# A change to a kernel

A Trainium2 kernel in raw Bass. Each change is traced through the code before it is run; then its result is given, and at the end why.

## The inputs

From the reference program:

~~~python
D_MODEL = 1024
BATCH = 1
SEQ = 512
DEPTH = 1
CHUNK = 64
Q_BLOCK = 128
EPS = 1e-6
NEG_INF = -1e30
N_ATTN_HEADS = 8
HEAD_DIM = D_MODEL // (2 * N_ATTN_HEADS)
V_HEAD_DIM = 2 * HEAD_DIM
QK_WIDTH = N_ATTN_HEADS * 2 * HEAD_DIM
ATTN_WIDTH = N_ATTN_HEADS * V_HEAD_DIM
D_RNN = (5 * D_MODEL) // 4
RNN_BLOCK = 64
N_RNN_BLOCKS = D_RNN // RNN_BLOCK
CONV_WIDTH = 4
RG_C = 8.0
N_BRANCH = 2
IN_SPLITS = (QK_WIDTH, 2 * QK_WIDTH, 2 * QK_WIDTH + ATTN_WIDTH,
             2 * QK_WIDTH + ATTN_WIDTH + D_RNN, 2 * QK_WIDTH + ATTN_WIDTH + 2 * D_RNN)
IN_COLS = 2 * QK_WIDTH + ATTN_WIDTH + 2 * D_RNN + N_BRANCH * D_MODEL
PEER_HEADS = 8
PEER_N_KEYS = 128
PEER_N_EXPERTS = PEER_N_KEYS ** 2
PEER_QDIM = 256
PEER_HALF = PEER_QDIM // 2
PEER_TOPK = 16
PEER_BLOCK = 128
MEM_LEN = 256
HEAD_DIM_2 = 64
ATTN_WIDTH_2 = D_MODEL // 2
N_Q_HEADS = ATTN_WIDTH_2 // HEAD_DIM_2
N_KV_HEADS = N_Q_HEADS // 4
Q_PER_KV = N_Q_HEADS // N_KV_HEADS
WINDOW = 128
BLOCK = 128
def setup_inputs(seed=0):
    out = dict(first_inputs(seed))
    for name, value in second_inputs(seed + 1).items():
        if name != "x":
            out[name + "_2"] = value
    return out
def setup_inputs(seed=0):
    import zlib
    import numpy as np
    out = dict(_drawn_inputs(seed))
    spreads = {}
    factors = {'b_gate': 4.836,
     'q_norm_g': 3.118,
     'k_norm_g': 2.879,
     'lambda_k2': 5.692,
     'subln_g': 2.781,
     'b_rg_a': 8.0,
     'b_rg_x': 8.0,
     'g_ffn1_2': 2.948,
     'g_mix_2': 3.229,
     'g_q_2': 8.0,
     'g_k_2': 8.0,
     'sinks_2': 200.0,
     'b_dw_2': 17.972,
     'g_conv_ln_2': 17.658,
     'b_conv_ln_2': 44.163,
     'g_mem_2': 8.0,
     'g_mq_2': 8.0,
     'g_mk_2': 8.0,
     'g_ffn2_2': 3.291}
    for name, (base, spread) in spreads.items():
        noise = np.random.default_rng([zlib.crc32(name.encode()), seed]).standard_normal(out[name].shape)
        drawn = base * np.exp(spread * noise) if base else spread * noise
        out[name] = jnp.asarray(drawn.astype(out[name].dtype))
    for name, factor in factors.items():
        out[name] = (out[name] * factor).astype(out[name].dtype)
    return out
~~~

## The kernel

This version passes the check below. Parts that the changes do not touch are left out, as marked.

~~~python
from contextlib import ExitStack
import concourse.bass as bass
from concourse import mybir
F32 = mybir.dt.float32
F32R = mybir.dt.float32r
BF16 = mybir.dt.bfloat16
U32 = mybir.dt.uint32
I32 = mybir.dt.int32
ALU = mybir.AluOpType
ACT = mybir.ActivationFunctionType
AX_X = mybir.AxisListType.X
T = 512
TD = 448
D = 1024
EPS = 1e-6
LAM_INIT = 0.2
INV_FREQ = [1.0, 0.1939227432012558, 0.03760603070259094, 0.007292664609849453,
            0.0014142135623842478, 0.00027424818836152554, 5.3182957344688475e-05,
            1.0313385246263351e-05]
PCOLS = {}
def _cols():
    at = 0
    for name, n in (("norm1_g", 8), ("b_gate", 16), ("q_norm_g", 1), ("k_norm_g", 1), ("subln_g", 1),
                    ("conv_w", 40), ("conv_b", 10), ("b_rg_a", 10), ("b_rg_x", 10), ("rg_lambda", 10),
                    ("norm2_g", 8), ("g_ffn1_2", 8), ("g_mix_2", 8), ("g_q_2", 1), ("g_k_2", 1),
                    ("sinks_2", 8), ("w_dw_2", 62), ("b_dw_2", 2), ("g_conv_ln_2", 2),
                    ("b_conv_ln_2", 2), ("g_mem_2", 8), ("g_mq_2", 1), ("g_mk_2", 1), ("g_ffn2_2", 8)):
        PCOLS[name] = at
        at += n
    return at
NP = _cols()
C_ID, C_ONE, C_BLK, C_IOTA, C_PERM, C_MASK2, C_MASK1, C_INVF, C_EPS, C_EPS2, C_HPI, C_TOK, NC_ = (
    0, 128, 256, 384, 512, 640, 896, 960, 961, 962, 963, 964, 968)
FG = [(0, 8), (8, 8), (16, 6)]
EARLY = 0
def unit_order():
# ... lines 37 to 62 left out
    for g in range(16):
        for half in range(2):
            u += [("pv", (g * 2 + half) * 4 + p, 1024) for p in range(4)]
    for f in ("1", "2"):
        if f == "2":
# ... lines 68 to 79 left out
    def __init__(self, sem, step=1):
        self.sem, self.step, self.n, self.at = sem, step, 0, {}
    def up(self, *names):
        self.n += self.step
        for name in names:
            self.at[name] = self.n
        return self.sem
class Blank:
    def then_inc(self, sem, n):
        return self
class Count:
    def one(self, *a, **k):
        return Blank()
# ... lines 93 to 95 left out
class Waits:
    def __init__(self, eng, units):
        self.eng, self.seen, self.units, self.j = eng, {}, units, 0
    def wait_ge(self, signal, name):
        counting = not self.eng
        v = name if isinstance(name, int) else signal.at.get(name, 0) if counting else signal.at[name]
        if v > self.seen.get(id(signal), 0) and not counting:
            self.seen[id(signal)] = v
            self.eng.wait_ge(signal.sem, v)
    def unit(self, name, i):
        j = self.j
        assert self.units[j][:2] == (name, i), (self.units[j], name, i)
        self.j += 1
        return j
def f(ap):
    return ap.bitcast(F32)
# ... lines 112 to 169 left out
def peer_order():
    out, s = [], 0
    def u(n):
        nonlocal s
        for _ in range(min(n, 1024 - s)):
            out.append(("u", s))
            s += 1
# ... lines 177 to 179 left out
    out.append(("sk", 0, 1))
    for n, step in enumerate((("top", 0, 0), ("top", 0, 1), ("cand", 0), ("best", 0), ("pick", 0, 0), ("pick", 0, 1), ("share", 0))):
        out.append(step + ((0, 2),))
        u((4, 4, 8, 8, 4, 4, 8)[n])
    for h in range(8):
# ... lines 185 to 197 left out
        for c in range(2):
            out.append(("pick", h, c, bs))
            u(8)
        out.append(("share", h, bs))
# ... lines 202 to 220 left out
def mixer_unit(step, late=False):
    what, at = step[0], 1 if late else 0
    if what in ("v2", "u0", "ug0"):
        return "w_in2", {"v2": 5, "u0": 6, "ug0": 8}[what], 1024
    if what == "proj" and step[2] == at:
        x = step[1]
        return "w_in2", {"u1": 7, "ug1": 9}[x] if x in ("u1", "ug1") else IN2[x[1]], 1024
    if what == "taps" and step[2] == at:
        return "w_dwd", step[1], 1024 if step[1] < 3 else 896
    if what == "early" and step[2] == at:
        return "w_out2", step[1], 1024
    return None
# ... lines 233 to 235 left out
    before = {0: "kt", 1: ("qt", 0), 4: "ug0"}
    past, turn = {"scores": -1, "taps": 0}, [0]
    def take(x):
        free = [b for b in (0, 1, 4) if b not in held]
        if not free:
            return False
        b = min(free, key=lambda z: ((0, 1, 4).index(z) - turn[0]) % 3)
        turn[0] = (0, 1, 4).index(b) + 1
        held.add(b)
        bank[x] = (b, before[b])
        before[b] = x
        return True
    def done(x):
        held.discard(bank[x][0])
# ... lines 250 to 346 left out
    def tap():
        step = next(taps, None)
        if step:
            out.append(step)
    side, beside, late = fill(), chain(), []
    def more():
        next(side, None)
        next(beside, None)
# ... lines 355 to 390 left out
def build(nc, a, out):
    with ExitStack() as ctx:
        signals = []
        def signal(name, step=1):
            signals.append(Signal(ctx.enter_context(nc.semaphore(name)), step))
            return signals[-1]
        base = 16512
        pos = [base]
        def at(name, cols, dt, offset=None, size=4):
            off = pos[0] if offset is None else offset
            t = nc.alloc_sbuf_tensor_at(name, [128, cols], dt, offset=off)
            if offset is None:
                pos[0] += (cols * size + 31) // 32 * 32
            return t, off
        NRAW, NW = 5, 5
        raw_t, _ = at("raw", NRAW * 1024, F32)
        whl_t, _ = at("whl", NW * 2048, F32R)
        X_t, _ = at("X", 4096, F32)
        H_t, h_off = at("H", 8192, F32R)
        GA_t, _ = at("GA", 8192, F32, offset=h_off)
        S_t, s_off = at("S", 16384, F32R)
        ST_t, _ = at("ST", 16384, F32, offset=s_off)
        scr_t, scr_off = at("scr", 10 * 512, F32)
        scr_r, _ = at("scr_r", 10 * 512, F32R, offset=scr_off)
        pad_t, pad_off = at("pad", 2 * 544, F32)
        pad_r, _ = at("pad_r", 2 * 544, F32R, offset=pad_off)
        place_t, _ = at("place", 512, I32, offset=pad_off)
        cst_t, _ = at("cst", NC_, F32)
        prm_t, _ = at("prm", NP, F32)
        cos_t, _ = at("rope", 1024, F32)
        idb_t, _ = at("idb", 128, BF16, size=2)
        m2b_t, _ = at("m2b", 256, BF16, size=2)
        m1b_t, _ = at("m1b", 64, BF16, size=2)
        sm_t, _ = at("sm", 256, F32)
        su_t, _ = at("su", 256, U32)
        assert pos[0] <= nc.sbuf_usable_end
        pb = ctx.enter_context(nc.psum_tensor("pb", [128, 4096], F32))
        bank = [pb[:, 512 * i:512 * i + 512] for i in range(8)]
        gd = nc.dram_tensor("gd", [128, 128, 512], F32).ap()
        ad = nc.dram_tensor("ad", [128, 128, 512], F32).ap()
        gates = nc.dram_tensor("gates", [16, 128, 512], F32).ap()
        def cst(c, n):
            return cst_t[:, c:c + n]
        def prm(name, i=0, n=1):
            return prm_t[:, PCOLS[name] + i:PCOLS[name] + i + n]
        ident, ones, blk, iota = cst(C_ID, 128), cst(C_ONE, 128), cst(C_BLK, 128), cst(C_IOTA, 128)
        perm, invf, eps, eps2, hpi = cst(C_PERM, 128), cst(C_INVF, 1), cst(C_EPS, 1), cst(C_EPS2, 1), cst(C_HPI, 1)
        def cut(ap, n, w=512):
            return [ap[:, w * k:w * k + w] for k in range(n)]
        X = cut(X_t, 8)
        Hh, Hl = cut(H_t, 8), cut(H_t[:, 4096:8192], 8)
        scr = cut(scr_t, 10)
        pad = cut(pad_t, 2, 544)
        ST = ST_t[:, :]
        units = unit_order()
        unit_at = {u[:2]: j for j, u in enumerate(units)}
        def region(o, n):
            return S_t[:, o:o + n]
        def regionf(o, n):
            return ST_t[:, o:o + n]
        def raw(j):
            return raw_t[:, j % NRAW * 1024:j % NRAW * 1024 + units[j][2]]
        def whi(j, o=0, n=None):
            return whl_t[:, j % NW * 2048 + o:j % NW * 2048 + o + (n or units[j][2])]
        def wlo(j, o=0, n=None):
            return whi(j, 1024 + o, n or units[j][2])
        prod, act, dve, pool = signal("pe_products"), signal("act_results"), signal("dve_results"), signal("pool_results")
        w_hi, w_lo = signal("weight_high_parts"), signal("weight_low_parts")
        w_in = [signal(f"weights_landed{i}", 16) for i in range(NRAW)]
        x_in = [signal(f"x_landed{i}", 16) for i in range(4)]
        cst_in, prm_in, lam_in = signal("constants_landed", 16), signal("parameters_landed", 16), signal("lambdas_landed", 16)
        pos_in, mem_in = signal("positions_landed", 16), [signal(f"memory_landed{i}", 16) for i in range(4)]
        gate_out = [signal(f"gate_stored{i}", 16) for i in range(3)]
        gate_in = [signal(f"gate_landed{i}", 16) for i in range(4)]
        spilled = [signal(f"acts_stored{i}", 16) for i in range(3)]
        zeroed = signal("table_of_weights_cleared", 16)
        put_in = [signal(f"shares_added{i}", 16) for i in range(3)]
        tail_in, picked = signal("last_tokens_lists_landed", 16), signal("last_tokens_acts_landed", 16)
        row_in = [signal(f"rows_of_second_table_landed{i}", 16) for i in range(4)]
        gd_in = [signal(f"first_weights_landed{i}", 16) for i in range(4)]
        g_out = [signal(f"shares_stored{i}", 16) for i in range(2)]
        ga_in = [signal(f"acts_and_weights_landed{i}", 16) for i in range(4)]
        x_out = signal("result_stored", 16)
        rh, rl = cut(S_t, 10), cut(S_t[:, 5120:10240], 10)
        rhf, rlf = cut(ST_t, 10), cut(ST_t[:, 5120:10240], 10)
        cvh, cvl = cut(S_t[:, 10240:12288], 4), cut(S_t[:, 12288:14336], 4)
        sum_sq, one_sq = pad[0][:, 32:544], pad[1][:, 32:544]
        neglam = sm_t[:, 5:6]
        sq = [sm_t[:, 16 + 10 * i:26 + 10 * i] for i in range(6)]
        nsp = sq[4]
        oh, ol, ohf, olf = cut(S_t, 8), cut(S_t[:, 4096:8192], 8), cut(ST_t, 8), cut(ST_t[:, 4096:8192], 8)
        qk = [cut(S_t[:, 8192 + 2048 * i:10240 + 2048 * i], 4) for i in range(2)]
        qkf = [cut(ST_t[:, 8192 + 2048 * i:10240 + 2048 * i], 4) for i in range(2)]
        vv = [cut(S_t[:, 12288 + 1024 * i:13312 + 1024 * i], 2) for i in range(2)]
        vvf = [cut(ST_t[:, 12288 + 1024 * i:13312 + 1024 * i], 2) for i in range(2)]
        dts = [cut(S_t[:, 14336 + 1024 * i:15360 + 1024 * i], 2) for i in range(2)]
        tbank, obank = bank[6], bank[7]
        small = [sm_t[:, 128 + 32 * i:160 + 32 * i] for i in range(4)]
        gh, gl, first_q = oh, ol, (sum_sq, one_sq)
        o_root = [scr[8]] * 7 + [scr[7]]
        mh, ml = cut(S_t[:, 8192:12288], 8), cut(S_t[:, 12288:16384], 8)
        qh, ql = [region(15360, 512), region(14336, 512)], [region(15872, 512), region(14848, 512)]
        vals = sm_t[:, 0:128].rearrange("p (c b k) -> p c b k", c=2, b=4)
        idxf = sm_t[:, 128:256].rearrange("p (c b k) -> p c b k", c=2, b=4)
        idxu = su_t[:, 0:128].rearrange("p (c b k) -> p c b k", c=2, b=4)
        posu, pt = su_t[:, 128:192], su_t[:, 192:256]
        I1, I2, TS = scr[0], scr[1], scr[2]
        I1v, I2v, TSv = (z.rearrange("p (b h k) -> p b h k", b=4, h=8) for z in (I1, I2, TS))
        pq_bank, sk_bank = (2, 6), (3, 7)
        tok = cst(C_TOK, 4).unsqueeze(2).to_broadcast([128, 4, 16])
        place = place_t[:, :].rearrange("p (b h k) -> p b h k", b=4, h=8)
        over = ST[:, 3456:3840]
        I1t, I2t, TSt = cut(over, 3, 128)
        share_t, act_t, sel, tail_w = (sm_t[:, 64 * i:64 * i + 64] for i in range(4))
        picks, expert = su_t[:, 0:64], su_t[:, 64:128]
        place_u = place_t[:, :].bitcast(U32).rearrange("p (b h k) -> p b h k", b=4, h=8)
        tail_sum = scr_t[:, 0:1024]
        tail_row = [scr_t[:, 1024 * i + 1024:1024 * i + 2048] for i in range(4)]
        a_rows = ad.rearrange("i p t -> (i p t)").unsqueeze(1)
        stage = [ST[:, 3840 + 4096 * i:7936 + 4096 * i].rearrange("p (i t) -> p i t", i=128) for i in range(2)]
        hot1, hot2 = scr[3:7], cut(ST[:, 12032:14080], 4)
        gbank = [4, 5, 2, 3]
        g_rows = gd.rearrange("i p t -> (i p t)").unsqueeze(1)
        g_clear = gd.rearrange("i p t -> (i p t)").rearrange("(z p f) -> z p f", z=32, p=128)
        def share_of(h):
            return ST_t[:, 3264 + 64 * (h % 2):3328 + 64 * (h % 2)]
        def ga(p):
            o = (ST_t[:, 8192:16384] if p < 4 else GA_t)[:, 2048 * (p % 4):2048 * (p % 4) + 2048]
            return o[:, 0:2 * TD], o[:, 1024:1024 + 2 * TD]
        def dense(d, p):
            return d[2 * p:2 * p + 2, :, 0:TD].rearrange("i p t -> p i t")
        wac = [(region(8192 * i, 4096), region(8192 * i + 4096, 4096)) for i in range(2)]
        def hid(i):
            i %= 16
            return region(1024 * i, 512), region(1024 * i + 512, 512)
        def down_bank(gi, m):
            return 4 + (8 * (gi - 1) + m) % 3
        nh, nl = cut(S_t[:, 6144:8192], 8, 256), cut(S_t[:, 14336:16384], 8, 256)
        yh, yl, yhf, ylf = cut(S_t, 8), cut(S_t[:, 4096:8192], 8), cut(ST_t, 8), cut(ST_t[:, 4096:8192], 8)
        kh, kl, vh, vl = cut(S_t[:, 8192:10240], 4)
        khf, klf, vhf, vlf = cut(ST_t[:, 8192:10240], 4)
# ... lines 532 to 539 left out
        def wide(x):
            return x.rearrange("p (c k) -> p c k", c=2)
# ... lines 542 to 549 left out
        def mix_row(n):
            return n // 4 if n < 16 else n // 4 + 2
        def mix_from(n):
            i, b = n // 4, n % 4
            if i > 3:
                return 0, 256, 0
            return (0 if b else 128), 257, 128 * (b - 1)
# ... lines 557 to 569 left out
        def tensor(eng, e):
            q = Waits(eng, units)
            def triple(o, lh, ll, h, l, start, stop):
                e.matmul(o, lh, h, start=start, stop=False, skip_group_check=True)
                e.matmul(o, lh, l, start=False, stop=False, skip_group_check=True)
                return e.matmul(o, ll, h, start=False, stop=stop, skip_group_check=True)
            def linear(j, o, hh, hl, ready, done, ks=range(8), kk=8, n=T, start=True, stop=True):
                q.wait_ge(w_lo, j + 1)
                for k in ks:
                    q.wait_ge(dve, ready[k])
                    c = slice(128 * k, 128 * k + 128)
                    last = triple(o[:, 0:n], whi(j)[:, c], wlo(j)[:, c], hh[k], hl[k],
                                  start and k == 0, stop and k == kk - 1)
                if k == kk - 1:
                    last.then_inc(prod.up(("w", j), done), 1)
            def two(j, outs, hh, hl, ready, done, tag=None):
                for k in range(8):
                    if k == 4 and tag:
                        sum_of(tag)
                    q.wait_ge(dve, ready[k])
                    c = slice(128 * k, 128 * k + 128)
                    for i in range(2):
                        q.wait_ge(w_lo, j + i + 1)
                        last = triple(outs[i], whi(j + i)[:, c], wlo(j + i)[:, c], hh[k], hl[k], k == 0, k == 7)
                        if k == 7:
                            last.then_inc(prod.up(("w", j + i), done[i]), 1)
            def sum_of(tag):
                q.wait_ge(pool, ("sq", tag))
                e.matmul(bank[7], ones, sum_sq, start=True, stop=True, skip_group_check=True).then_inc(
                    prod.up(("sums", tag)), 1)
            def sums(tag, sq, b, lhs=ones):
                for k, s in enumerate(sq):
                    q.wait_ge(act, ("sq", tag, k))
                    last = e.matmul(b, lhs, s, start=k == 0, stop=k == len(sq) - 1, skip_group_check=True)
                last.then_inc(prod.up(("sums", tag)), 1)
            h1 = [("h", "1", k) for k in range(8)]
            def gates_of_rnn(m):
                j = q.unit("w_in", 52 + m)
                q.wait_ge(act, ("r_sig", m - 2) if m > 1 else 0)
                linear(j, bank[4 + 2 * (m % 2)], Hh, Hl, h1, ("rgate", m))
            def first_half(m):
                j = q.unit("w_brr", 2 * m)
                q.wait_ge(act if m < 4 else dve, [("xr_raw", 8), ("xr_raw", 9), ("gelu", 8), ("gelu", 9)][m] if m < 4 else ("m", m - 4))
                linear(j, bank[m % 4], rh[0:5], rl[0:5], [("rnn", c) for c in range(5)], ("brr1", m), range(5), 5, stop=False)
# ... lines 614 to 787 left out
            def experts():
# ... lines 789 to 843 left out
                for g in range(16):
                    w = wac[g % 2]
                    for half in range(2):
                        for p in range(4):
                            j = q.unit("pv", (2 * g + half) * 4 + p)
                            q.wait_ge(w_lo, j + 1)
                            q.wait_ge(dve, ("wact", g, p))
                            for i in range(2):
                                for d in range(4):
                                    m = 4 * half + d
                                    if p == 0 and i == 0:
                                        if g:
# ... lines 856 to 863 left out
                                    if (g, p, i) == (15, 3, 1):
                                        q.wait_ge(dve, ("tail", 63))
                                        last = e.matmul(bank[m][:, TD:T], tail_sum[:, 128 * m:128 * m + 128], sel, start=True,
                                                        stop=True, skip_group_check=True)
# ... lines 868 to 908 left out
                def memory(c):
                    j = q.unit("w_mkv", c)
                    linear(j, bank[2 + c], nh, nl, hm, ("mem", c), n=256)
# ... lines 912 to 919 left out
                def empty(x):
                    b, before = mixbank[x]
                    if before:
                        q.wait_ge(*mixed_out(before))
                    return bank[b]
# ... lines 925 to 1078 left out
        def scalar(eng, e):
            q, hi_done, logs = Waits(eng, units), [0], [False]
            def table(func, own=False):
                if func == ACT.Ln or (func == ACT.Exp and not own):
                    if not logs[0]:
                        e.preload_act_table_set("natural_log_exp_and_others")
                    logs[0] = True
                elif func != ACT.Square:
                    logs[0] = False
            def run(func, o, x, own=False, **kw):
                table(func, own)
                return e.activation(o, x, func, **kw)
            def copy(o, x):
                return e.activation(o, x, ACT.Copy)
            def split(upto):
                while hi_done[0] < min(upto, len(units)):
                    j = hi_done[0]
                    q.wait_ge(w_in[j % NRAW], 16 * (j // NRAW + 1))
                    q.wait_ge(prod, ("w", j - NW) if j >= NW else 0)
                    copy(whi(j), raw(j)).then_inc(w_hi.up(), 1)
                    hi_done[0] += 1
            def weights(name, i):
                split(q.unit(name, i) + NW - 1)
            def root(name, src, r, width, sum_of, gain=1.0, bias=None):
                ln, rs = name
                q.wait_ge(prod, sum_of)
                run(ACT.Ln, r, src, scale=gain / width, bias=eps if bias is None else bias).then_inc(act.up(ln), 1)
                q.wait_ge(act, act.n)
                run(ACT.Exp, r, r, scale=-0.5).then_inc(act.up(rs), 1)
            def gained(tag, k, ready, gain, hi):
                q.wait_ge(dve, ready)
                e.activation(hi[k], X[k], ACT.Copy, scale=prm(gain, k)).then_inc(act.up(("ghi", tag, k)), 1)
            def norm(tag, sq, r, b, hi, mid=lambda: None, free=()):
                mid()
                root((("ln", tag), ("rstd", tag)), b, r, D, ("sums", tag))
                for k in range(8):
                    for signal_, name in free:
                        q.wait_ge(signal_, name)
                    q.wait_ge(dve, ("scaled", tag, k))
                    copy(hi[k], sq[k]).then_inc(act.up(("hhi", tag, k)), 1)
            def gates_of_rnn(m):
                weights("w_in", 52 + m)
                q.wait_ge(prod, ("rgate", m))
                if m > 1:
                    q.wait_ge(gate_out[m % 2], ("gate", m - 2))
                run(ACT.Sigmoid, scr[6 + m % 2], bank[4 + 2 * (m % 2)], bias=prm("b_gate", 8 + m)).then_inc(
                    act.up(("rgate", m)), 1)
# ... lines 1126 to 1150 left out
            def rnn_high(pair):
                for c in pair:
                    q.wait_ge(dve, ("rnn_out", c))
                    copy(rh[c], rlf[c]).then_inc(act.up(("rnn_hi", c)), 1)
# ... lines 1155 to 1298 left out
            def experts():
# ... lines 1300 to 1340 left out
                for g in range(16):
                    for half in range(2):
                        for p in range(4):
                            weights("pv", (2 * g + half) * 4 + p)
                            if half == 0 and g < 15:
                                acts(g + 1, (p,))
                            elif half and g == 15:
                                gained("3", p, ("pv", 15, p), "g_ffn1_2", Hh)
                for k in range(4, 8):
                    gained("3", k, ("pv", 15, k), "g_ffn1_2", Hh)
            def acts(g, ps=range(4)):
                for p in ps:
                    n = 4 * g + p
                    q.wait_ge(dve, ("weighed", n))
                    if g > 1:
                        q.wait_ge(prod, ("pv", g - 2, 7))
                    elif g == 1:
                        q.wait_ge(dve, ("wact", 0, 3))
                    copy(wac[g % 2][0][:, 1024 * p:1024 * p + 2 * TD], ga(n)[1]).then_inc(act.up(("wact_hi", n)), 1)
# ... lines 1360 to 1382 left out
            def before_mixer():
                q.wait_ge(dve, "angle")
                cs, sn = cos_t[:, 0:512], cos_t[:, 512:1024]
                run(ACT.Sin, sn, scr[1]).then_inc(act.up("sin"), 1)
                q.wait_ge(dve, "abs_angle")
                run(ACT.Sin, cs, scr[3], scale=-1.0, bias=hpi).then_inc(act.up("cos"), 1)
                for _ in range(9):
                    yield
                norm("m", mem_s, scr[8][:, 0:256], bank[7][:, 0:256], nh,
                     free=[(prod, ("down", "3", 2, 7))])
            def mixer():
                def memory():
                    for c in range(3):
                        weights("w_mkv", c)
# ... lines 1397 to 1523 left out
        def vector(eng, e):
            q, lo_done = Waits(eng, units), [0]
            def then(inst, *names):
                inst.then_inc(dve.up(*names), 1)
                q.wait_ge(dve, dve.n)
            def tt(o, x, y, op):
                return e.tensor_tensor(o, x, y, op)
            def ts(o, x, s1, op0, s2=None, op1=None):
                if op1 is None:
                    return e.tensor_scalar(o, x, s1, None, op0)
                return e.tensor_scalar(o, x, s1, s2, op0, op1)
            def stt(o, x, s, y, op0, op1):
                return e.scalar_tensor_tensor(out=o, in0=x, scalar=s, in1=y, op0=op0, op1=op1)
            def split(upto):
                while lo_done[0] < min(upto, len(units)):
                    j = lo_done[0]
                    q.wait_ge(w_hi, j + 1)
                    tt(wlo(j), raw(j), f(whi(j)), ALU.subtract).then_inc(w_lo.up(), 1)
                    lo_done[0] += 1
            def weights(name, i):
                split(q.unit(name, i) + NW - 1)
            def gained(tag, k, gain, hi, lo, done):
                q.wait_ge(act, ("ghi", tag, k))
                stt(lo[k], X[k], prm(gain, k), f(hi[k]), ALU.mult, ALU.subtract).then_inc(dve.up(done), 1)
            def norm(tag, xs, gains, sq, r, hi, lo, mid=lambda: None):
                mid()
                for k in range(9):
                    if k < 8:
                        q.wait_ge(act, ("rstd", tag))
                        stt(sq[k], xs[k], gains[k], r, ALU.mult, ALU.mult).then_inc(dve.up(("scaled", tag, k)), 1)
                    if k:
                        q.wait_ge(act, ("hhi", tag, k - 1))
                        tt(lo[k - 1], sq[k - 1], f(hi[k - 1]), ALU.subtract).then_inc(dve.up(("h", tag, k - 1)), 1)
            def gains(name):
                return [prm(name, k) for k in range(8)]
# ... lines 1559 to 1617 left out
            def rnn_low(pair):
                for c in pair:
                    q.wait_ge(act, ("rnn_hi", c))
                    tt(rl[c], rlf[c], f(rh[c]), ALU.subtract).then_inc(dve.up(("rnn", c)), 1)
# ... lines 1622 to 1670 left out
            def scaled_o(heads):
                for o in heads:
                    q.wait_ge(act, ("o_r", o))
                    stt(olf[o], olf[o], prm("subln_g"), o_root[o], ALU.mult, ALU.mult).then_inc(dve.up(("o_scaled", o)), 1)
                    q.wait_ge(act, ("o_hi", o))
                    tt(ol[o], olf[o], f(oh[o]), ALU.subtract).then_inc(dve.up(("o", o)), 1)
            def largest(n, banks, keys, sink=None):
                mx, nm = small[n % 4][:, 0:2], small[n % 4][:, 4:6]
                e.tensor_reduce(mx[:, 0:1], banks[0][:, 0:keys], AX_X, ALU.max)
                then(e.tensor_reduce(mx[:, 1:2], banks[1][:, 0:keys], AX_X, ALU.max))
                if sink is None:
                    ts(nm, mx, -0.125, ALU.mult).then_inc(dve.up(("max", n)), 1)
                else:
                    then(stt(mx, mx, 0.125, sink, ALU.mult, ALU.max))
                    ts(nm, mx, -1.0, ALU.mult).then_inc(dve.up(("mmax", n)), 1)
# ... lines 1686 to 1751 left out
            def best16(v, ix, x, spare, *names):
                then(e.max(v[:, 0:8], x))
                then(e.max_index(ix[:, 0:8], v[:, 0:8], x))
                then(e.match_replace(spare, v[:, 0:8], x, -3.0e38))
                then(e.max(v[:, 8:16], spare))
                then(e.max_index(ix[:, 8:16], v[:, 8:16], spare), *names)
            def experts():
                norm("2", X, gains("norm2_g"), scr, scr[8], Hh, Hl)
                q.wait_ge(prod, ("out", 7))
                for step in choice:
# ... lines 1762 to 1802 left out
                                   ST[:, 1024 + 256 * b:1280 + 256 * b])
                    elif what == "best":
                        h, (b0, b1) = step[1:]
                        for b in range((b0 + b1) // 2, b1):
                            best16(TSv[:, b, h, :], posu[:, 16 * b:16 * b + 16], ST[:, 256 * b:256 * b + 256],
                                   ST[:, 1024 + 256 * b:1280 + 256 * b])
                        soft, top = share_of(h).rearrange("p (b k) -> p b k", b=4)[:, b0:b1], TSv[:, b0:b1, h, :]
                        tt(soft, top, top[:, :, 0:1].to_broadcast([128, b1 - b0, 16]), ALU.subtract).then_inc(
                            dve.up(("shifted", h, b0)), 1)
                    elif what == "pick":
                        h, c, (b0, b1) = step[1:]
                        s, n = slice(16 * b0, 16 * b1), 16 * (b1 - b0)
                        it = iota[:, 0:16].unsqueeze(1).to_broadcast([128, n, 16])
                        if c == 0:
                            then(ts(pt[:, s], posu[:, s], 4, ALU.logical_shift_right))
                        else:
                            then(ts(pt[:, s], posu[:, s], 15, ALU.bitwise_and))
                        then(e.tensor_copy(pf2[:, s], pt[:, s]))
                        then(tt(eq3[:, s, :], it, pf2[:, s].unsqueeze(2).to_broadcast([128, n, 16]), ALU.is_equal))
                        for b in range(b0, b1):
                            then(tt(eq[:, b], eq[:, b], idxf[:, c, b, :].unsqueeze(1).to_broadcast([128, 16, 16]), ALU.mult))
                        then(e.tensor_reduce((I1v, I2v)[c][:, b0:b1, h, :], eq[:, b0:b1], AX_X, ALU.add))
                    elif what == "share":
                        h, (b0, b1) = step[1:]
                        top, soft = TSv[:, b0:b1, h, :], share_of(h).rearrange("p (b k) -> p b k", b=4)[:, b0:b1]
                        total, at_ = sm_t[:, b0:b1], ST[:, 3392:3456].rearrange("p (b k) -> p b k", b=4)[:, b0:b1]
                        then(stt(at_, I1v[:, b0:b1, h, :], 128.0, I2v[:, b0:b1, h, :], ALU.mult, ALU.add))
                        then(stt(at_, at_, 512.0, tok[:, b0:b1], ALU.mult, ALU.add))
                        then(e.tensor_copy(place[:, b0:b1, h, :], at_))
                        q.wait_ge(act, ("shares", h, b0))
                        then(e.tensor_reduce(total, soft, AX_X, ALU.add))
                        then(e.reciprocal(total, total))
                        then(tt(top, soft, total.unsqueeze(2).to_broadcast([128, b1 - b0, 16]), ALU.mult),
                             ("shared", h, 1), *([("shared", h, 0)] if b0 == 0 else []))
                    elif what == "over":
                        e.tensor_copy(picks[64:128, :].rearrange("p (h k) -> p h k", h=8), place_u[64:128, 3, :, 8:16])
                        e.tensor_copy(share_t[64:128, :].rearrange("p (h k) -> p h k", h=8), TSv[64:128, 3, :, 8:16])
                        tt(sel, ident[:, 0:64], ident[:, 64:128], ALU.add).then_inc(dve.up("tails"), 1)
                        q.wait_ge(prod, "over")
                        then(e.tensor_copy(over, bank[6][:, 0:384]), "over")
                    elif what == "rows":
                        n = step[1]
                        if n == 4:
                            q.wait_ge(tail_in, "lists")
                            ts(expert, picks, 9, ALU.logical_shift_right).then_inc(dve.up("experts"), 1)
                        o1, o2 = hot1[n % 4], hot2[n % 4]
                        if n > 3:
                            q.wait_ge(prod, ("g", n - 4))
                        tt(o1.rearrange("p (u i) -> p u i", u=4), iota.unsqueeze(1).to_broadcast([128, 4, 128]),
                           I1t[:, 4 * n:4 * n + 4].unsqueeze(2).to_broadcast([128, 4, 128]), ALU.is_equal)
                        for k in range(4 * n, 4 * n + 4):
                            c = slice(128 * (k % 4), 128 * (k % 4) + 128)
                            ts(o2[:, c], iota, I2t[:, k:k + 1], ALU.is_equal, TSt[:, k:k + 1], ALU.mult).then_inc(
                                dve.up(("hot", k)), 1)
                acts(0)
                for g in range(16):
                    for half in range(2):
                        for p in range(4):
                            weights("pv", (2 * g + half) * 4 + p)
                            if half == 0 and g < 15:
                                acts(g + 1, (p,))
                            elif half and g == 15:
                                gained("3", p, "g_ffn1_2", Hh, Hl, ("h", "3", p))
                            tail(8 * g + 4 * half + p - 32)
                        for d in range(4):
                            m, t = 4 * half + d, slice(0, TD if g < 15 else T)
                            q.wait_ge(prod, ("pv", g, m))
                            tt(X[m][:, t], X[m][:, t], bank[m][:, t], ALU.add).then_inc(dve.up(("pv", g, m)), 1)
                            if g == 15 and m > 4:
                                gained("3", m - 1, "g_ffn1_2", Hh, Hl, ("h", "3", m - 1))
                gained("3", 7, "g_ffn1_2", Hh, Hl, ("h", "3", 7))
            def tail(j):
                if j == -1:
                    q.wait_ge(picked, ("pick", 63))
                    then(tt(tail_w, share_t, act_t, ALU.mult))
                elif 0 <= j < 64:
                    w = tail_w[:, j:j + 1]
                    q.wait_ge(row_in[j % 4], ("row", j))
                    if j == 0:
                        ts(tail_sum, tail_row[0], w, ALU.mult).then_inc(dve.up(("tail", 0)), 1)
                    else:
                        q.wait_ge(dve, ("tail", j - 1))
                        stt(tail_sum, tail_row[j % 4], w, tail_sum, ALU.mult, ALU.add).then_inc(dve.up(("tail", j)), 1)
            def acts(g, ps=range(4)):
                for p in ps:
                    n = 4 * g + p
                    x, y = ga(n)
                    if n < 4:
                        q.wait_ge(gd_in[n], ("gd", n))
                    q.wait_ge(ga_in[n % 4], ("ga", n))
                    tt(y, x, y, ALU.mult).then_inc(dve.up(("weighed", n)), 1)
                    q.wait_ge(act, ("wact_hi", n))
                    c = slice(1024 * p, 1024 * p + 2 * TD)
                    tt(wac[g % 2][1][:, c], y, f(wac[g % 2][0][:, c]), ALU.subtract).then_inc(dve.up(("wact", g, p)), 1)
            def ffn(tag):
                f_ = "1" if tag == "3" else "2"
                beside = before_mixer() if tag == "3" else iter(())
                for gi in range(4):
                    for i in range(FG[gi][0], sum(FG[gi])) if gi < 3 else ():
                        weights("wg" + f_, i)
                        weights("wu" + f_, i)
                        s, up = scr[6 + i % 2], scr[4 + i % 2]
                        q.wait_ge(act, ("rstd", tag))
                        q.wait_ge(prod, ("gate", tag, i))
                        tt(s, bank[i % 2], scr[8], ALU.mult).then_inc(dve.up(("gated", tag, i)), 1)
                        q.wait_ge(prod, ("up", tag, i))
                        tt(up, bank[2 + i % 2], scr[8], ALU.mult).then_inc(dve.up(("upped", tag, i)), 1)
                        q.wait_ge(act, ("silu", tag, i))
                        q.wait_ge(dve, ("upped", tag, i))
                        tt(s, s, up, ALU.mult).then_inc(dve.up(("hidden", tag, i)), 1)
                        q.wait_ge(act, ("hid_hi", tag, i))
                        tt(hid(i)[1], s, f(hid(i)[0]), ALU.subtract).then_inc(dve.up(("hid", tag, i)), 1)
                    if gi:
                        for m in range(8):
                            weights("wd" + f_, (gi - 1) * 8 + m)
                            q.wait_ge(prod, ("down", tag, gi, m))
                            stt(X[m], bank[down_bank(gi, m)], 0.5, X[m], ALU.mult, ALU.add).then_inc(
                                dve.up(("ffn", tag, gi, m)), 1)
                            if gi > 1:
                                next(beside, None)
                for _ in beside:
                    pass
            def before_mixer():
                for i in range(2):
                    e.memset(pad[i][:, 0:32], 0.0)
                ang, n, r = scr[1], scr[2], scr[3]
                q.wait_ge(pos_in, "positions")
                then(e.tensor_copy(n, scr[0].bitcast(I32)), "positions_read")
                then(ts(ang, n, invf, ALU.mult))
                then(ts(n, ang, 0.15915494309189535, ALU.mult))
                then(ts(n, n, 12582912.0, ALU.add))
                then(ts(n, n, -12582912.0, ALU.add))
                for c in (6.28125, 0.0019350051879882812, 3.0199e-07):
                    then(stt(ang, n, -c, ang, ALU.mult, ALU.add))
                then(ts(ang, ang, 3.1415925, ALU.min, -3.1415925, ALU.max), "angle")
                stt(r, ang, -1.0, ang, ALU.mult, ALU.max).then_inc(dve.up("abs_angle"), 1)
                for _ in range(9):
# ... lines 1940 to 1942 left out
                def memory():
                    for c in range(3):
                        weights("w_mkv", c)
                def sink(i):
                    e.tensor_copy(both[:, :, 256:257], prm("sinks_2", 2 * i, 2).unsqueeze(2)).then_inc(dve.up(("sink", i)), 1)
# ... lines 1948 to 2058 left out
                        row = step[1] if step[1] < 4 else step[1] + 2
                        q.wait_ge(act, ("y_hi", row))
                        tt(yl[row], ylf[row], f(yh[row]), ALU.subtract).then_inc(dve.up(("y", row)), 1)
                for m in range(8):
                    if m > 2:
                        weights("w_out2", m)
                    q.wait_ge(prod, ("out2", m))
                    tt(X[m], X[m], bank[out_bank[m][0]], ALU.add).then_inc(dve.up(("x", "4", m)), 1)
                    if m > 1:
                        gained("5", m - 2, "g_ffn2_2", Hh, Hl, ("h", "5", m - 2))
                for k in (6, 7):
                    gained("5", k, "g_ffn2_2", Hh, Hl, ("h", "5", k))
            def by_position(x, s, b, turned, sin_done, done, before=None):
                q.wait_ge(prod, turned)
                if before:
                    q.wait_ge(dve, before)
                tt(s, b, cos_t[:, 512:1024], ALU.mult).then_inc(dve.up(sin_done), 1)
                tt(x, x, cos_t[:, 0:512], ALU.mult).then_inc(dve.up(), 1)
                q.wait_ge(dve, dve.n)
                tt(x, x, s, ALU.add).then_inc(dve.up(done), 1)
            recurrence()
            first_attention()
            merge()
            experts()
            ffn("3")
            mixer()
            ffn("5")
        def gpsimd(eng, e):
            q = Waits(eng, units)
            def squares(tag, xs, ready):
                for k, x in enumerate(xs):
                    q.wait_ge(*ready(k))
                    q.wait_ge(pool, pool.n)
                    e.tensor_tensor(one_sq if k else sum_sq, x, x, ALU.mult).then_inc(pool.up(), 1)
                    if k:
                        q.wait_ge(pool, pool.n)
                        e.tensor_tensor(sum_sq, sum_sq, one_sq, ALU.add).then_inc(
                            pool.up(*([("sq", tag)] if k == len(xs) - 1 else [])), 1)
            q.wait_ge(cst_in, "cst")
            squares("2", X, lambda k: (dve, ("x", "1", k)))
            q.wait_ge(zeroed, "cleared")
            for h in range(8):
                for b in range(3):
                    q.wait_ge(dve, ("shared", h, b // 2))
                    if h:
                        q.wait_ge(put_in[b], ("g", h - 1))
                    for k in range(16):
                        e.indirect_dma_start(g_rows, bass.IndirectOffsetOnAxis(ap=place[:, b, h, k:k + 1], axis=0),
                                             TSv[:, b, h, k:k + 1], None, compute_op=ALU.add).then_inc(
                            put_in[b].up(("g", h)), 16)
            q.wait_ge(prod, ("g", 15))
            q.wait_ge(prod, ("sk", 15))
            for i in range(2):
                q.wait_ge(g_out[i], ("g", i))
            for b in range(3):
                q.wait_ge(put_in[b], ("g", 7))
            for p in range(4):
                e.dma_start(ga(p)[0].rearrange("p (i t) -> p i t", i=2), dense(gd, p)).then_inc(gd_in[p].up(("gd", p)), 16)
            q.wait_ge(tail_in, "lists")
            q.wait_ge(dve, "experts")
            for i in range(3):
                q.wait_ge(spilled[(125 + i) % 3], ("act", 125 + i))
            for j in range(64):
                e.indirect_dma_start(act_t[:, j:j + 1], None, a_rows,
                                     bass.IndirectOffsetOnAxis(ap=picks[:, j:j + 1], axis=0)).then_inc(
                    picked.up(("pick", j)), 16)
            q.wait_ge(prod, "over")
            for j in range(64):
                if j > 3:
                    q.wait_ge(dve, ("tail", j - 4))
                e.indirect_dma_start(tail_row[j % 4], None, a["pv_rows"],
                                     bass.IndirectOffsetOnAxis(ap=expert[:, j:j + 1], axis=0)).then_inc(
                    row_in[j % 4].up(("row", j)), 16)
            squares("3", X, lambda k: (dve, ("pv", 15, k)))
            q.wait_ge(prod, ("sums", "3"))
            squares("m", scr[0:4], lambda k: (mem_in[k], ("mem", k)))
            q.wait_ge(prod, ("sums", "m"))
            squares("4", X, lambda k: (dve, ("ffn", "3", 3, k)))
            squares("5", X, lambda k: (dve, ("x", "4", k)))
        def sync(eng, e):
            q, loaded = Waits(eng, units), [0]
            def load(upto):
                while loaded[0] < min(upto, len(units)):
                    j = loaded[0]
                    name, i, n = units[j]
                    if j >= NRAW:
                        q.wait_ge(w_lo, j - NRAW + 1)
                    e.dma_start(raw(j), a[name][i, :, 0:n]).then_inc(w_in[j % NRAW].up(), 16)
                    loaded[0] += 1
            def weights(name, i):
                load(q.unit(name, i) + NW - 1 + NRAW)
            def load_x(name):
                for i in range(4):
                    e.dma_start(X_t[:, 1024 * i:1024 * i + 1024].rearrange("p (k t) -> p k t", k=2),
                                a["x"][:, 2 * i:2 * i + 2, :]).then_inc(x_in[i].up((name, i)), 16)
            def load_gate(m, s, landed):
                q.wait_ge(gate_out[m % 2 if m < 8 else 2], ("gate", m))
                e.dma_start(scr[s], gates[m, :, :]).then_inc(gate_in[landed].up(("gate", m)), 16)
            def rnn_gate(m):
                weights("w_in", 52 + m)
                if m < 6:
                    q.wait_ge(act, ("rgate", m))
                    e.dma_start(gates[m, :, :], scr[6 + m % 2]).then_inc(gate_out[m % 2].up(("gate", m)), 16)
            def recurrence():
                e.dma_start(prm_t[:, :], a["prm"]).then_inc(prm_in.up("prm"), 16)
                load_x("x")
                e.dma_start(cst_t[:, :], a["cst"]).then_inc(cst_in.up("cst"), 16)
                load(NRAW)
                e.dma_start(scr[9][:, 0:256], a["lambdas"]).then_inc(lam_in.up("lambdas"), 16)
                load(NRAW + 2)
                for c in range(0, 10, 2):
                    for d in (c, c + 1):
                        weights("w_in", 24 + d)
                        weights("w_in", 34 + d)
                    if c:
                        if c < 8:
                            rnn_gate(c - 2)
                            rnn_gate(c - 1)
                        weights("w_rg", c - 2)
                        weights("w_rg", c - 1)
                for m in range(4):
                    weights("w_brr", 2 * m)
                q.wait_ge(dve, ("h", "1", 7))
                q.wait_ge(dve, "lambda_sums")
                load_gate(0, 8, 0)
                load_gate(1, 9, 1)
                weights("w_rg", 8)
                weights("w_rg", 9)
                rnn_gate(6)
# ... lines 2188 to 2195 left out
            def first_attention():
                for step in attention:
                    what, h = step[0], step[1]
                    if what in ("q0", "k0", "v0", "g0"):
                        weights("w_in", {"q0": 0, "k0": 8, "v0": 16, "g0": 44}[what] + h)
                        e.dma_start(g_clear[4 * h + ("q0", "k0", "v0", "g0").index(what)], a["zeros"]).then_inc(
                            zeroed.up("cleared"), 16)
                    elif what == "g1":
                        q.wait_ge(act, ("gate_raw", h))
                        e.dma_start(gates[8 + h, :, :], scr[9]).then_inc(gate_out[2].up(("gate", 8 + h)), 16)
# ... lines 2206 to 2233 left out
            def experts():
                for step in choice:
# ... lines 2236 to 2249 left out
                    elif what == "over":
                        q.wait_ge(dve, "tails")
                        e.dma_start(picks[0:64, :].rearrange("p (h k) -> p h k", h=8), place_u[64:128, 3, :, 0:8]).then_inc(
                            tail_in.up("lists"), 16)
                        e.dma_start(share_t[0:64, :].rearrange("p (h k) -> p h k", h=8), TSv[64:128, 3, :, 0:8]).then_inc(
                            tail_in.up("lists"), 16)
                    elif what == "put" and step[1] % 8 == 7:
                        i = step[1] // 8
# ... lines 2258 to 2266 left out
                for g in range(16):
                    for half in range(2):
                        for p in range(4):
                            weights("pv", (2 * g + half) * 4 + p)
                            if half == 0 and g < 14:
                                load_ga(4 * (g + 2) + p)
            def ffn(tag):
# ... lines 2274 to 2289 left out
            def mixer():
                for c in range(4):
                    weights("w_mkv", c)
                for c in (4, 0):
                    weights("w_in2", c)
                for step in mixing:
                    unit = mixer_unit(step)
                    if unit:
                        weights(*unit[:2])
                for m in range(3, 8):
                    weights("w_out2", m)
# ... lines 2301 to 2319 left out
        def _(eng):
            sync(eng, eng)
        @block.scalar
        def _(eng):
            scalar(eng, eng)
        @block.vector
        def _(eng):
            vector(eng, eng)
        @block.gpsimd
        def _(eng):
            gpsimd(eng, eng)
        @block.tensor
        def _(eng):
            tensor(eng, eng)
def _layout(inputs):
# ... lines 2335 to 2337 left out
    def tiles(w):
        k, n = w.shape
        return np.ascontiguousarray(
            w.reshape(k // 128, 128, n // 128, 128).transpose(2, 1, 0, 3).reshape(n // 128, 128, k))
    def cols(v):
        v = v.reshape(-1)
        if v.size < 128:
            v = np.tile(v, 128 // v.size)
        return v.reshape(-1, 128).T
# ... lines 2347 to 2391 left out
    def setc(name, v):
        p[:, PCOLS[name]:PCOLS[name] + v.shape[1]] = v
# ... lines 2394 to 2422 left out
def kernel(**inputs):
# ... lines 2424 to 2429 left out
    for name, v in _layout(inputs).items():
        v = _np.ascontiguousarray(v)
        arrays[f"in_{name}"] = v
        args[name] = nc.dram_tensor(f"in_{name}", v.shape, _mybir.dt.from_np(v.dtype), kind="ExternalInput").ap()
    out = nc.dram_tensor("out_x", (D, T), F32, kind="ExternalOutput").ap()
# ... lines 2435 to 2438 left out
~~~

## The check

Each version is built for the chip and then run in the instruction-level simulator with its race detector on. The run must end, and the outputs must be finite and agree with the reference within bounds. A version can fail by a data race, a semaphore race, a deadlock, NaN or inf, wrong values, a read of memory that it has not written, or a refusal by the build. The simulator fills memory that was never written with NaN and refuses most reads of bytes that still belong to an earlier tile.

## Change 1, to the kernel above

~~~diff
--- before.py
+++ after.py
@@ -465,7 +465,7 @@
         spilled = [signal(f"acts_stored{i}", 16) for i in range(3)]
         zeroed = signal("table_of_weights_cleared", 16)
         put_in = [signal(f"shares_added{i}", 16) for i in range(3)]
-        tail_in, picked = signal("last_tokens_lists_landed", 16), signal("last_tokens_acts_landed", 16)
+        tail_in, picked = signal("last_tokens_lists_landed", 16), [signal(f"last_tokens_acts_landed{i}", 16) for i in range(2)]
         row_in = [signal(f"rows_of_second_table_landed{i}", 16) for i in range(4)]
         gd_in = [signal(f"first_weights_landed{i}", 16) for i in range(4)]
         g_out = [signal(f"shares_stored{i}", 16) for i in range(2)]
@@ -1863,7 +1863,7 @@
                                 acts(g + 1, (p,))
                             elif half and g == 15:
                                 gained("3", p, "g_ffn1_2", Hh, Hl, ("h", "3", p))
-                            tail(8 * g + 4 * half + p - 32)
+                            tail(8 * g + 4 * half + p - 40)
                         for d in range(4):
                             m, t = 4 * half + d, slice(0, TD if g < 15 else T)
                             q.wait_ge(prod, ("pv", g, m))
@@ -1873,7 +1873,8 @@
                 gained("3", 7, "g_ffn1_2", Hh, Hl, ("h", "3", 7))
             def tail(j):
                 if j == -1:
-                    q.wait_ge(picked, ("pick", 63))
+                    q.wait_ge(picked[0], ("pick", 62))
+                    q.wait_ge(picked[1], ("pick", 63))
                     then(tt(tail_w, share_t, act_t, ALU.mult))
                 elif 0 <= j < 64:
                     w = tail_w[:, j:j + 1]
@@ -2119,9 +2120,11 @@
             for i in range(3):
                 q.wait_ge(spilled[(125 + i) % 3], ("act", 125 + i))
             for j in range(64):
+                if j > 1:
+                    q.wait_ge(picked[j % 2], ("pick", j - 2))
                 e.indirect_dma_start(act_t[:, j:j + 1], None, a_rows,
                                      bass.IndirectOffsetOnAxis(ap=picks[:, j:j + 1], axis=0)).then_inc(
-                    picked.up(("pick", j)), 16)
+                    picked[j % 2].up(("pick", j)), 16)
             q.wait_ge(prod, "over")
             for j in range(64):
                 if j > 3:
~~~

### Trace

1. The diff, in order.
   - `picked` changes from one signal to a list of two, `last_tokens_acts_landed0` and `1`.
   - `tail(8 * g + 4 * half + p - 32)` becomes `- 40`. This moves the calls that read `act_t`, `share_t`, `tail_w`, `row_in[0..3]`, `tail_row[0..3]` and `tail_sum`.
   - `tail(-1)` now waits on `picked[0]` for `("pick", 62)` and on `picked[1]` for `("pick", 63)`.
   - The Pool gather loop waits, from j = 2, on `picked[j % 2]` for `("pick", j - 2)`, and increments `picked[j % 2]`.

2. Names and values of the split signal. j = 0 records `("pick", 0)` in `picked[0]` as 16, j = 1 records 16 in `picked[1]`, and j = 2 records 32 in `picked[0]`. At the end j = 62 records 512 in `picked[0]` and j = 63 records 512 in `picked[1]`. The keys that vector uses, 62 on list entry 0 and 63 on entry 1, both exist. `Waits` keys `seen` by `id(signal)`, so the two signals do not mask each other. Both are made through `signal(...)`, which appends to `signals`, as the entries of `row_in` are.

3. Does the new Pool wait ask for something not yet issued? At j = 2 it waits for `picked[0]` at 16, raised by gather 0, issued two places earlier on the same queue. At j = 33 it waits for `picked[1]` at 16 × 16 = 256, from gather 31. At j = 63 it waits for `picked[1]` at 496, from gather 61. Every target lies behind the wait, so no cycle starts here.

4. Can another increment meet one of these waits early? The Trainium skill's DMA page warns that two DMAs in flight on one semaphore can fill each other's count. Here gather j is issued only after j - 2 has reached its full count on that semaphore, so each semaphore has one gather in flight. Both final 512 values require all 32 gathers of their parity, so all 64 columns of `act_t` have landed before `tt(tail_w, share_t, act_t, ALU.mult)`.

5. The shifted index by hand. At g = 0 the first value is -40, for which `tail` does nothing. j = -1 falls where 8g + 4·half + p = 39: g = 4, half 1, p = 3. j = 0 falls at 40: g = 5, half 0, p = 0. j = 31 falls at 71: g = 8, half 1, p = 3. j = 63 falls at 103: g = 12, half 1, p = 3. The last call is 127 - 40 = 87, outside `0 <= j < 64`. All 65 steps still happen once and in order.

6. Is the final consumer still served? Tensor waits `q.wait_ge(dve, ("tail", 63))` only at `(g, p, i) == (15, 3, 1)`, and vector issues that step at g = 12. Vector's g = 12 waits depend on tensor groups up to 12, not on group 15. No loop.

7. Pool against vector on the rows. Row j waits `("tail", j - 4)` when j > 3, while tail j waits `("row", j)`. Rows 0 to 3 need no tail; row 4 needs tail 0, row 63 needs tail 59. Tail -1 needs only the picks, which Pool issues before the rows. The picks wait on `tail_in`, `"experts"` and `spilled`, all unchanged. Pool then reaches `squares("3", ...)`, which waits `("pv", 15, 0)`, after g = 12. This closes.

8. Does the later finish collide with a reuse of the row buffers? `tail_row[0..3]` covers `scr[2]` to `scr[9]`, and `tail_sum` covers `scr[0]` and `scr[1]`. The printed pv branches of act and vector write Hh, Hl, wac and X, not scr. The writes of `scr[8]` for tag "3" follow `("sums", "3")`, hence the group 15 adds. The sync loads into `scr[0:4]` are in left-out lines of `ffn`. However, sync gets there only after `weights("pv", 127)` has loaded nine units ahead, each behind `w_lo` of five units earlier; vector issues those splits in group 15. That is three groups after tail 63.

9. Small operands. `act_t`, `tail_w` and `share_t` sit in `sm_t[:, 0:256]`, and `expert` and `picks` in `su_t`. No printed line of groups 11 to 15 overwrites them; `small` is used in the attention parts. The new waits add no compute operand, and the gather's shape is unchanged. One more semaphore brings the printed list to roughly 55, under the 256 on the core, of which some are reserved.

10. Any other use of `picked` as a single signal? None appears in the printed lines; left-out lines cannot be judged.

11. Weighing. No fault was met. The riskiest access is the read of `act_t` in `tail(-1)`, closed by the two waits for picks 62 and 63. The next is the longer life of `tail_row`, closed by tail 63 falling in group 12. The forecast is that the version passes, with finish order and sums as before.

Verdict before the run: it passes the check (chance of passing: 94 in 100).

### Result

The version passed the check.

## Why change 1 passed

A near version failed with a semaphore race:

~~~text
SemaphoreRace: Pool (I-11857) waits for semaphore $138 last_tokens_acts_landed >= 16, which can be met by Pool (I-11851) (incremented it to 16) and also by Pool (I-11854) (incremented it to 32): on hardware the wait may pass after either.
~~~

From that version to this one:

~~~diff
--- before.py
+++ after.py
@@ -466,5 +466,5 @@
         zeroed = signal("table_of_weights_cleared", 16)
         put_in = [signal(f"shares_added{i}", 16) for i in range(3)]
-        tail_in, picked = signal("last_tokens_lists_landed", 16), signal("last_tokens_acts_landed", 16)
+        tail_in, picked = signal("last_tokens_lists_landed", 16), [signal(f"last_tokens_acts_landed{i}", 16) for i in range(2)]
         row_in = [signal(f"rows_of_second_table_landed{i}", 16) for i in range(4)]
         gd_in = [signal(f"first_weights_landed{i}", 16) for i in range(4)]
@@ -1874,5 +1874,6 @@
             def tail(j):
                 if j == -1:
-                    q.wait_ge(picked, ("pick", 63))
+                    q.wait_ge(picked[0], ("pick", 62))
+                    q.wait_ge(picked[1], ("pick", 63))
                     then(tt(tail_w, share_t, act_t, ALU.mult))
                 elif 0 <= j < 64:
@@ -2121,8 +2122,8 @@
             for j in range(64):
                 if j > 1:
-                    q.wait_ge(picked, ("pick", j - 2))
+                    q.wait_ge(picked[j % 2], ("pick", j - 2))
                 e.indirect_dma_start(act_t[:, j:j + 1], None, a_rows,
                                      bass.IndirectOffsetOnAxis(ap=picks[:, j:j + 1], axis=0)).then_inc(
-                    picked.up(("pick", j)), 16)
+                    picked[j % 2].up(("pick", j)), 16)
             q.wait_ge(prod, "over")
             for j in range(64):
~~~

The fragile place is the wait added inside Pool's gather loop, `if j > 1: q.wait_ge(picked[j % 2], ("pick", j - 2))`. The wait itself leaves two gathers in flight. At j = 2, gathers 0 and 1 are both outstanding, and the wait asks only for gather 0.

With one signal, as in the near version, that wait is `>= 16`. Gather 0 takes the count to 16 and gather 1 to 32, so either can satisfy it. The message names exactly these: I-11857 waits, and I-11851 and I-11854 increment.

With `picked[j % 2].up(("pick", j))`, gather 1 raises the other semaphore. On `picked[0]` only gather 0 can reach 16, because gather 2 is issued after the wait. The same holds up to j = 63, which waits for 496 on `picked[1]`.

The last reader is also covered: picks 62 and 63 each stand at 512, so all 64 columns have landed.

The original kernel also shared one semaphore, but waited only once, for the whole 1024, which needs every increment.

The deciding rule is in the message, and the Trainium skill's DMA page agrees: one semaphore per in-flight slot, since completions of a later DMA can fill an earlier one's count. The effect of the near version on a chip was not run.

The trace in hindsight. The forecast was right. Step 4 decided it: one gather in flight per semaphore, hence one possible increment behind each wait. The counts 256, 496 and 512, the tail positions 39, 40, 71 and 103, and the 55 semaphores recount correctly.

Step 8 has one false count: "has loaded nine units ahead". `load` stops before `q.unit(name, i) + 9`, so the last load is eight units ahead; the wait still lands on a split that vector makes in group 15, so the conclusion stands. Its list of writes is also incomplete: vector's pv branch also writes `y` of `ga(n)` and, through `tail`, `tail_sum` in `scr[0]` and `scr[1]`, and both engines write the weight halves in `whl_t`; none of these touches `tail_row`.

Steps 8 and 10 leaned on left-out lines, for the scr loads in `ffn` and other uses of `picked`. The pass settles both for the simulator.

To carry over. When a wait for one particular DMA is added inside a loop that keeps several DMAs in flight, check that no in-flight DMA that the wait does not count increments the same semaphore, unless that increment is ordered after the counted ones; a wait for the full total, as in the original, does not need that.
